# A change to a kernel

A Trainium2 kernel in raw Bass. Each change is traced through the code before it is run; then its result is given, and at the end why.

## The inputs

From the reference program:

~~~python
D_MODEL = 1024
BATCH = 1
SEQ = 256
DEPTH = 2
N_A_LAYERS = DEPTH // 2
N_B_LAYERS = DEPTH - N_A_LAYERS
MIX_W = D_MODEL
MEM_LEN = 256
MEM_HEADS = 4
MEM_HEAD_DIM = 64
MEM_W = MEM_HEADS * MEM_HEAD_DIM
SEQ_MIX_W = MIX_W - MEM_W
HGRN_EXPAND = 128
HGRN_HEADS = SEQ_MIX_W // HGRN_EXPAND
HGRN_DK = HGRN_EXPAND
HGRN_DV = SEQ_MIX_W // HGRN_HEADS
HGRN_CHUNK = 64
SB_HEAD_DIM = 64
SB_HEADS = SEQ_MIX_W // SB_HEAD_DIM
SB_BLOCK = 128
A_IN_W = 4 * SEQ_MIX_W + MEM_W
B_IN_W = SEQ_MIX_W + MEM_W
N_GROUPS = 4
EXPERTS_PER_GROUP = 4
N_EXPERTS = N_GROUPS * EXPERTS_PER_GROUP
TOP_K_IN_GROUP = 2
D_EXPERT = 256
DEEPNORM_ALPHA = (2 * DEPTH) ** 0.25
DEEPNORM_BETA = (8 * DEPTH) ** -0.25
LN_EPS = 1e-5
RMS_EPS = 1e-6
DEPTH_2 = 1
N_MIXERS = 2
N_ATTN_LAYERS = (DEPTH_2 + N_MIXERS - 1) // N_MIXERS
N_SSM_LAYERS = DEPTH_2 // N_MIXERS
ATTN_HEAD_DIM = 64
ATTN_HEADS = D_MODEL // ATTN_HEAD_DIM
Q_BLOCK = 128
SSM_EXPAND = 2
SSM_D_INNER = SSM_EXPAND * D_MODEL
SSM_HEAD_DIM = 64
def setup_inputs(seed=0):
    out = dict(first_inputs(seed))
    for name, value in second_inputs(seed + 1).items():
        if name != "x":
            out[name + "_2"] = value
    return out
def setup_inputs(seed=0):
    import zlib
    import numpy as np
    out = dict(_drawn_inputs(seed))
    spreads = {}
    factors = {'mem': 3.185,
     'a_gnorm': 8.0,
     'w_mem_kv': 3.141,
     'b_group': 8.0,
     'b_router': 8.0,
     'ln_mix_b_2': 2.844,
     'ffn_conv_b_2': 8.0,
     'ln_ffn_b_2': 2.956,
     'ple_b_gate_2': 24.108}
    for name, (base, spread) in spreads.items():
        noise = np.random.default_rng([zlib.crc32(name.encode()), seed]).standard_normal(out[name].shape)
        drawn = base * np.exp(spread * noise) if base else spread * noise
        out[name] = __import__('jax').numpy.asarray(drawn.astype(out[name].dtype))
    for name, factor in factors.items():
        out[name] = (out[name] * factor).astype(out[name].dtype)
    return out
~~~

## The kernel

This version passes the check below. Parts that the changes do not touch are left out, as marked.

~~~python
import math
from contextlib import ExitStack
import concourse.bass as bass
from concourse import mybir
F32 = mybir.dt.float32
F32R = mybir.dt.float32r
I32 = mybir.dt.int32
I8 = mybir.dt.int8
ALU = mybir.AluOpType
ACT = mybir.ActivationFunctionType
AX = mybir.AxisListType.X
P = 128
D = 1024
T = 256
TB = T // P
KC = D // P
SEQ_W = 768
# ... lines 18 to 36 left out
HALF = 2048
RING = 4
# ... lines 39 to 41 left out
_sizes = [("A_Q", 3), ("A_F", 3), ("A_IG", 6), ("A_QM", 1), ("MK0", 1), ("MV0", 1),
# ... lines 43 to 51 left out
SLABS = 3 * RING
# ... lines 53 to 62 left out
GU_AT = [STREAM.index(("G", 2 * _p, 0)) for _p in range(PAIRS)]
DN_AT = [STREAM.index(("D", 2 * _p, 0)) for _p in range(PAIRS)]
def fills(h):
    return h // RING + 1 + (len(STREAM) // SLABS) * sum(h >= AT[e] for e in ("E0", "E1"))
def kept_at(layer, s):
    base = AT[f"E{layer}"]
    if s < RING:
        return "raw", (base + s) % RING
    j, part = divmod(s - RING, 2)
    return ("hi", "lo")[part], (base + j) % RING
def landed_at(layer, n):
    turn, s = divmod(n, SLABS)
    if s >= RING:
        return 32 * (len(STREAM) // SLABS * layer + turn + 1)
    base, slot = AT[f"E{layer}"], (AT[f"E{layer}"] + s) % RING
    return 32 * (sum(h % RING == slot for h in range(base)) + len(STREAM) // SLABS * layer + turn + 1)
def both(n):
    return n - n % 2 + 2
def slab_freed(part, h):
    for layer in range(2):
        j = h - AT[f"E{layer}"]
        if 0 <= j < RING:
            s = {"raw": j, "hi": RING + 2 * j, "lo": RING + 2 * j + 1}[part]
            return len(STREAM) * layer + both(len(STREAM) - SLABS + s)
    return None
# ... lines 88 to 93 stand in the diff
_order = []
def _unit(name, h, n, banks, who):
    UNITS[name] = (h, n, banks, who)
    _order.append(name)
for _j in range(3):
    _unit(f"A_Q{_j}", AT["A_Q"] + _j, 1, [_j], "a")
for _j in range(3):
    _unit(f"A_F{_j}", AT["A_F"] + _j, 1, [(3 + _j) % 4], "v")
for _j, _w in enumerate("aaa"):
# ... lines 103 to 112 left out
for _j, _name in enumerate(("B_K0", "B_Q0", "B_QM", "B_K1", "B_Q1", "B_K2", "B_Q2")):
# ... lines 114 to 123 left out
def drained_by(name, who):
    upto = _order[:_order.index(name) + 1]
    return sum(who in UNITS[u][3] for u in upto)
def free_waits(name):
    i = _order.index(name)
    last = {}
# ... lines 130 to 132 left out
    return sorted({last[b] for b in UNITS[name][2] if b in last}, key=_order.index)
class Tally:
    def __init__(self, eng, sem):
        self.eng, self.sem, self.n, self.dyn = eng, sem, 0, None
# ... lines 137 to 140 left out
    def settle(self, but=0):
        n = self.n - but
        self.eng.wait_ge(self.sem, n if self.dyn is None else self.dyn + n)
# ... lines 144 to 151 left out
def build(nc, a, out, FAST_LIMIT=SLOTS):
    ctx = ExitStack()
    with ctx:
# ... lines 155 to 158 left out
        def over(name, of, shape, dt=F32, at=0):
            return nc.alloc_sbuf_tensor_at(name, shape, dt, offset=starts[of] + 4 * at)
        sems = {}
        def sem(name):
            if name not in sems:
                sems[name] = ctx.enter_context(nc.semaphore(name))
            return sems[name]
        raw = sb("raw", [P, RING, HALF])
        w_hi = sb("w_hi", [P, RING, HALF], F32R)
        w_lo = sb("w_lo", [P, RING, HALF], F32R)
        x_res = sb("x_res", [P, TB, D])
        xt = sb("xt", [P, 2, KC, T], F32R)
        xt_hi, xt_lo = xt[:, 0, :, :], xt[:, 1, :, :]
        mixed = sb("mixed", [P, TB, D])
        gain = sb("gain", [P, 2, D])
        mt_hi = sb("mt_hi", [P, KC, T], F32R)
        mt_lo = sb("mt_lo", [P, KC, T], F32R)
# ... lines 176 to 186 left out
        before = sb("before", [P, P])
# ... lines 188 to 196 left out
        r_w = sb("r_w", [P, 2, KC, 20])
        ln_fm = sb("ln_fm", [P, 2, 2, KC])
# ... lines 199 to 201 left out
        f_w = sb("f_w", [P, KC, 2, 16], F32R)
# ... lines 203 to 217 left out
        hi_as_raw = over("hi_as_raw", "w_hi", [P, RING, HALF])
        lo_as_raw = over("lo_as_raw", "w_lo", [P, RING, HALF])
        x_slots = [over("x_slots0", "mt_hi", [P, KC, T]), over("x_slots1", "mt_lo", [P, KC, T])]
        ht = over("ht", "ht_hi", [P, 2, 2, T])
        y_parts = [[over(f"y_{part}{i}", of, [P, 2, 512], F32R, at) for part, at in (("hi", a0), ("lo", a0 + 1024))]
                   for i, (of, a0) in enumerate((("arena", 2048), ("arena", 4096), ("mixed", 0)))]
        psum = ctx.enter_context(nc.psum_tensor("psum", [P, 8, 512], F32))
        def ar(at, *dims):
            n = 1
            for d in dims:
                n *= d
            v = arena[:, at:at + n]
            if len(dims) == 2:
                v = v.rearrange("p (a b) -> p a b", a=dims[0])
# ... lines 232 to 237 stand in the diff
        x_hi, x_lo = (t[:].rearrange("p (b k) t -> p b (k t)", b=TB) for t in (xt_hi, xt_lo))
        xt_raw = ar(0, KC, T)
        bias_sb, bias_fox = ar(1536, P), ar(1664, P)
        logits_t = ar(8192, T)
        pl_bias = ar(7680, D)
        p_in_t = ar(8704, TB, 256)
        pp = [mem_k[:].rearrange("p l c t -> p (l c t)"), mem_v[:].rearrange("p l m c -> p (l m c)")]
        raw_in = [sem(f"raw_in{i}") for i in range(RING)]
# ... lines 246 to 249 left out
        hi_split = sem("hi_split")
        lo_split = sem("lo_split")
        half_used = sem("half_used")
        drained_a, drained_v = sem("drained_a"), sem("drained_v")
        tr_done, tr_hi, tr_lo = sem("tr_done"), sem("tr_hi"), sem("tr_lo")
# ... lines 255 to 257 left out
        def w_half(h, part):
            return part[:, h % RING, :]
        slab_in = [sem(f"slab_in{i}") for i in range(SLABS - RING)]
        slab_used = sem("slab_used")
        def slab(layer, n):
            part, slot = kept_at(layer, n % SLABS)
            return {"raw": raw, "hi": hi_as_raw, "lo": lo_as_raw}[part][:, slot, :]
        def slab_sem(layer, n):
            part, slot = kept_at(layer, n % SLABS)
            return raw_in[slot] if part == "raw" else slab_in[n % SLABS - RING]
# ... lines 268 to 271 left out
        def _(sp):
            def send(slot, dst_src):
                for dst, src in dst_src:
                    sp.dma_start(dst, src).then_inc(raw_in[slot], 16)
            def fm(w, col):
                v = w.rearrange("(k p) n -> p k n", p=P)[:, :, col:col + 256]
                return lambda r: [(r.rearrange("p (k n) -> p k n", k=8)[:, 4 * i:4 * i + 4, :],
                                   v[:, 4 * i:4 * i + 4, :]) for i in range(2)]
# ... lines 280 to 283 left out
            def tm_rows(w, col, ks):
                v = w.rearrange("(k p) n -> p k n", p=P)[:, :, col:col + 512]
                return lambda r: [(r.rearrange("p (k n) -> p k n", k=4)[:, 2 * i:2 * i + 2, :],
                                   v[:, ks[2 * i]:ks[2 * i] + 2, :]) for i in range(2)]
            def rows(w, chunk):
                v = w.rearrange("(k p) n -> p k n", p=P)[:, chunk:chunk + 2, :]
                return lambda r: [(r.rearrange("p (k n) -> p k n", k=2)[:, i, :], v[:, i, :]) for i in range(2)]
            h = 0
            def put(make):
                nonlocal h
                if h >= RING:
# ... lines 295 to 300 stand in the diff
                base = AT[f"E{layer}"]
                assert h == base
                gate_up = a["gate_up"][layer]
                wd = a["w_down"][layer].rearrange("e (k p) n -> e p k n", p=P)
                for n, (kind, e, half) in enumerate(STREAM):
                    s = n % SLABS
                    if layer == 0 and n == SLABS - 2:
                        sp.wait_ge(sem("counted"), 2)
                    if n >= SLABS:
                        sp.wait_ge(slab_used, len(STREAM) * layer + both(n - SLABS))
                    elif s < RING:
                        sp.wait_ge(lo_split, base - RING + s + 1)
                    else:
                        sp.wait_ge(half_used, base - RING + (s - RING) // 2 + 1)
                    r, landed = slab(layer, n), slab_sem(layer, n)
                    if kind == "G":
                        for i in range(2):
                            cs = slice(HALF // 2 * i, HALF // 2 * i + HALF // 2)
                            sp.dma_start(r[:, cs], gate_up[e, half, :, cs]).then_inc(landed, 16)
                    else:
                        v = r.rearrange("p (k n) -> p k n", k=2)
                        for i in range(2):
                            sp.dma_start(v[:, i, :], wd[e, :, i, :]).then_inc(landed, 16)
            def gains(g, b, n):
                if n:
                    sp.wait_ge(ln_done, 4 * n)
# ... lines 327 to 334 stand in the diff
                    .then_inc(sem(f"x_in{c}"), 16)
                sp.dma_start(*first[c]).then_inc(raw_in[0] if c else sem("first_in"), 16)
# ... lines 337 to 346 stand in the diff
            put(fm(wa, 4 * SEQ_W))
            for half in range(2):
                put(fm(a["w_mem_kv"][0], MEM_W * half))
            put(fm(a["w_mem_kv"][1], MEM_W))
            for layer in range(2):
                if layer:
                    for half in range(2):
                        put(tm(a["w_kv_shared"], SEQ_W, half))
                    put(fm(a["w_kv_shared"], SEQ_W + 512))
                    for j in range(3):
                        put(fm(a["w_kv_shared"], 256 * j))
                        put(fm(a["b_w_in"][0], 256 * j))
                        if j == 0:
                            put(fm(a["b_w_in"][0], SEQ_W))
                    for half in range(2):
                        for j in range(2):
                            put(tm_rows(a["w_o"][1], 512 * j, O_ROWS[1][half]))
                else:
                    for half in range(2):
                        for j in range(2):
                            put(tm(a["w_o"][0], 512 * j, half))
                    put(fm(a["w_mem_kv"][1], 0))
                    sp.wait_ge(sem("mixed_ready"), 4)
                gains(a["ln_mix_g"][layer], a["ln_mix_b"][layer], 2 * layer)
                experts(layer)
            sp.dma_start(p_in_t, a["p_2"][0, 0].rearrange("(b p) d -> p b d", p=P)).then_inc(p_in, 16)
            wc = a["attn_w_in_2"][0]
            for j in range(2):
                for half in range(2):
                    put(tm(wc, 2 * D + 512 * j, half))
            for j in range(4):
                put(fm(wc, 256 * j))
                put(fm(wc, D + 256 * j))
            for half in range(2):
                for j in range(2):
                    put(tm(a["attn_w_out_2"][0], 512 * j, half))
            put(rows(a["ple_w_proj_2"][0], 0))
            gains(a["ln_mix_g_2"][0], a["ln_mix_b_2"][0], 4)
            sp.wait_ge(sem("logits"), 1)
            sp.dma_start(pl_bias, a["ple_b_gate_2"][0].rearrange("(o d) -> o d", o=1).to_broadcast([P, D]))\
                .then_inc(sem("pl_bias_in"), 16)
            wu2 = a["ffn_w_up_2"][0]
            for j in range(FC // 2):
                put(fm(wu2, FFN + 256 * j))
                put(fm(wu2, 256 * j))
            for j in range(FC // 2):
                put(rows(a["ffn_w_down_2"][0], 2 * j))
            gains(a["ln_ffn_g_2"][0], a["ln_ffn_b_2"][0], 5)
            for j in range(2):
                for half in range(2):
                    put(tm(a["ple_w_gate_2"][0], 512 * j, half))
            assert h == HALVES
            out_v = out[0].rearrange("(b p) d -> p b d", p=P)
            for n, (b, at, width) in enumerate(GATE_TILES):
                sp.wait_ge(sem("result"), n + 1)
                cs = slice(at, at + width)
                sp.dma_start(out_v[:, b, cs], x_res[:, b, cs]).then_inc(out_in, 16)
            sp.wait_ge(out_in, 16 * len(GATE_TILES))
# ... lines 405 to 416 left out
        def _(pool):
# ... lines 418 to 447 left out
            pool.nop().then_inc(consts, 1)
# ... lines 449 to 461 left out
            pool.nop().then_inc(consts, 1)
# ... lines 463 to 472 left out
            pool.nop().then_inc(sem("r_sums_in"), 1)
# ... lines 474 to 497 left out
        b_k = ar(1536, 6, T)
        b_qm = ar(3072, 2, T)
        b_s = ar(3584, 2, 2, 384)
        b_a = ar(5120, 2, 2, 384)
        c_q = ar(0, 8, T)
        c_k = ar(2048, 8, T)
        c_f = ar(4096, TB, FOX_HEADS)
        c_c = ar(4128, TB, P)
        c_p = ar(4608, 2, 2, 384)
        c_pt = ar(6144, 2, 2, 384)
        c_rows = perm[:].rearrange("p b t -> p (b t)")[:, 0:384]
        ff_t = ar(0, 2, 512)
        ff_g = ar(1024, 2, 512)
        ff_a = ar(2048, FC, T)
        pl_s = ar(0, 4, 512)
        ex_s = ar(0, 2, 2, 256)
        ex_h = ar(1024, 2, 2, 256)
# ... lines 515 to 521 left out
        def mem_work(layer, h):
            return ar(0 if layer == 0 else 6656, 4, 2, T)[:, h, :, :]
# ... lines 524 to 553 left out
        def small_parts(part):
            return [(f_w[:, :, part, :], small_w[:, 2, 0:128].rearrange("p (k e) -> p k e", k=KC))]
        @block.tensor
        def _(pe):
            def mm(o, l, r, start, stop, skip=False):
                return pe.matmul(o, l, r, start=start, stop=stop, skip_group_check=skip)
# ... lines 560 to 565 left out
                return ((hi, whi), (hi, wlo), (lo, whi))
            def nothing(share):
                pass
            def fm_half(name, xh, xl, s=None, after=nothing):
                h, _, banks, _ = UNITS[name]
                free(name)
                if h:
                    pe.wait_ge(lo_split, h + 1)
# ... lines 574 to 587 stand in the diff
                                  n == 2 * KC - 1 and i == 2, skip=True)
# ... lines 589 to 594 stand in the diff
                    tm256_block(name, b, xh, xl, after)
            def tm256_block(name, b, xh, xl, after=nothing, ks=range(KC)):
                h, _, banks, _ = UNITS[name]
                pe.wait_ge(lo_split, h + 1)
                wh, wl = (w_half(h, w).rearrange("p (k n) -> p k n", k=8) for w in (w_hi, w_lo))
                for k in ks:
                    ts = slice(P * b, P * b + P)
                    for i, (x, w) in enumerate(passes(xh[:, k, ts], xl[:, k, ts], wh[:, k, :], wl[:, k, :])):
                        last = mm(psum[:, banks[0], 256 * b:256 * b + 256], x, w,
                                  b == 0 and k == 0 and i == 0, b == 1 and k == KC - 1 and i == 2, skip=True)
                    if (b, k) == (1, KC - 1):
                        last.then_inc(half_used, 1)
                    after((KC * b + k + 1) / (2 * KC))
            def tm_half(h, half, banks, xh, xl, after=nothing):
                pe.wait_ge(lo_split, h + 1)
                wh, wl = (w_half(h, w).rearrange("p (k n) -> p k n", k=4) for w in (w_hi, w_lo))
                for b in range(TB):
                    for kk in range(4):
                        k = 4 * half + kk
                        ts = slice(P * b, P * b + P)
                        for i, (x, w) in enumerate(passes(xh[:, k, ts], xl[:, k, ts], wh[:, kk, :], wl[:, kk, :])):
                            last = mm(psum[:, banks[b], :], x, w, k == 0 and i == 0, k == KC - 1 and i == 2)
                        if (b, kk) == (1, 3):
                            last.then_inc(half_used, 1)
                        after((4 * b + kk + 1) / 8)
            def tm_block(h, half, b, bank, xh, xl, fresh=True):
                pe.wait_ge(lo_split, h + 1)
                wh, wl = (w_half(h, w).rearrange("p (k n) -> p k n", k=4) for w in (w_hi, w_lo))
                ts = slice(P * b, P * b + P)
                for kk in range(4):
                    k = 4 * half + kk
                    for i, (x, w) in enumerate(passes(xh[:, k, ts], xl[:, k, ts], wh[:, kk, :], wl[:, kk, :])):
                        last = mm(psum[:, bank, :], x, w, fresh and k == 0 and i == 0, k == KC - 1 and i == 2,
                                  skip=True)
                if b:
                    last.then_inc(half_used, 1)
# ... lines 631 to 633 left out
            def mark(banks):
                for bank in banks:
                    mm(psum[:, bank, :], zeros_r[:], zeros_r[:].rearrange("p (o n) -> p o n", o=1)
                       .to_broadcast([P, 4, P]), True, True, skip=True).then_inc(sem("marked"), 1)
            def turn(s, src, chunk0, n=4):
                if s >= 2:
                    pe.wait_ge(tr_lo, s - 1)
                bank = 4 + 2 * (s % 2)
                for c in range(n):
                    for b in range(TB):
                        k = chunk0 + c
                        last = pe.transpose(psum[:, bank + c // 2, T * (c % 2) + P * b:T * (c % 2) + P * b + P],
                                            src[:, b, P * k:P * k + P], ident[:])
                last.then_inc(tr_done, 1)
            def turn_block(s, n, b):
                pe.wait_ge(tr_lo, s)
                for k in range(KC):
                    if k % 4 == 0:
                        pe.wait_ge(ln_done, 4 * n + 2 * b + k // 4 + 1)
                    last = pe.transpose(turned(b)[:, k // 4, k % 4, :], x_res[:, b, P * k:P * k + P], ident[:])
                    if k % 4 == 3:
                        last.then_inc(tr_done, 1)
# ... lines 656 to 659 left out
            def split_ready(s):
                pe.wait_ge(tr_lo, s + 1)
            def turn_p():
# ... lines 663 to 665 left out
                        last = pe.transpose(psum[:, 7, T * c + P * b:T * c + P * b + P],
                                            p_in_t[:, b, P * c:P * c + P], ident[:])
                last.then_inc(tr_done, 1)
            pe.wait_ge(sem("zeros_set"), 1)
            keep_busy(9, 4)
            pe.wait_ge(sem("ident_set"), 1)
            pe.wait_ge(sem("x_in0"), 16)
# ... lines 673 to 682 stand in the diff
            for j in range(3):
                fm_half(f"A_F{j}", xt_hi, xt_lo)
            pe.wait_ge(tr_lo, 4)
            def a_step(st):
                p, i = divmod(st, STEPS)
                if i <= len(LEVELS):
                    pe.wait_ge(sem("x_ready"), decayed(st))
                else:
                    pe.wait_ge(drained_a, drained_by(f"A_Q{p}", "a"))
# ... lines 692 to 709 left out
            for n, h in enumerate(A_HALVES):
# ... lines 711 to 716 left out
                if name.startswith("A_IG"):
                    if h == UNITS[name][0]:
                        free(name)
                    tm_half(h, h - UNITS[name][0], UNITS[name][2], xt_hi, xt_lo, step_after)
                elif name == "A_QM":
                    fm_half(name, xt_hi, xt_lo, None, step_after)
                elif name == "MK0":
                    fm_half(name, mt_hi, mt_lo, None, step_after)
                else:
                    tm256(name, mt_hi, mt_lo, step_after)
            def mem_scores(layer, qm, h, bank):
                rows = slice(64 * (h % 2), 64 * (h % 2) + 64)
# ... lines 729 to 754 left out
            for p in range(3):
                for hh in range(2):
                    h = 2 * p + hh
                    cs = slice(P * h, P * h + P)
# ... lines 759 to 794 left out
            def project_chunks(layer, ks, b, js=(0, 1)):
                at, chunks = (0, B_CHUNK) if layer == 1 else (8, list(range(KC)))
                order = O_ROWS[layer][0] + O_ROWS[layer][1]
                for j in js:
                    for k in ks:
# ... lines 800 to 802 left out
                        pe.wait_ge(lo_split, h + 1)
                        pe.wait_ge(sem("unit_taken"), at + chunks.index(k) + 1)
# ... lines 805 to 810 left out
                        if b and kk == 3:
                            last.then_inc(half_used, 1)
# ... lines 813 to 847 left out
            def experts(layer):
# ... lines 849 to 919 left out
                def close_sums():
                    def part(p, c, b):
# ... lines 922 to 927 left out
                    for c in range(2):
                        part(PAIRS - 1, c, 0).then_inc(sem("moe_done"), 1)
                    part(PAIRS - 1, 0, 1).then_inc(sem("moe_done"), 1)
                    for p in range(PAIRS - HELD, PAIRS - 1):
                        part(p, 1, 1)
                    part(PAIRS - 1, 1, 1).then_inc(sem("moe_done"), 1)
# ... lines 934 to 980 left out
                def hooks(p):
                    g = p // 2
                    def after(k):
                        if k != 2:
                            return
                        if p == 0 and layer == 0:
                            pe.wait_ge(drained_a, drained_by("MK1", "a"))
                        if p == 1:
                            pe.wait_ge(s["perm_out"], 1)
                        if p % 2 == 0:
                            gates_of(g)
                        turn_perm(p)
                        if p == 1:
                            pe.wait_ge(h_ready, pair_of(layer, 1))
                        if p < 2:
                            gather_two(p)
                        else:
                            scatter(p - 2, range(1) if p == PAIRS - 1 else range(TB))
                        if p:
                            pe.wait_ge(s["gates_out"], g + 1)
                            pe.wait_ge(s["perm_out"], p + 1)
                            turn_h(p - 1)
                        if p > 1 and g < GROUPS - 1:
                            gather_two(p)
# ... lines 1005 to 1124 left out
            def middle(u):
# ... lines 1126 to 1131 left out
                for hh in range(2):
                    o, sp = psum[:, slot(u) + hh, :], b_s[:, p % 2, hh, :]
# ... lines 1134 to 1209 left out
            def fox_scores(p):
# ... lines 1211 to 1221 left out
                for hh in range(2):
                    h = 2 * p + hh
                    mm(o[hh][:, 0:384], c_pick[:, h:h + 1].to_broadcast([P, P]), c_rows,
                       False, False, skip=True)
# ... lines 1226 to 1256 left out
            def row_block(h, b, xh, xl, bank, first, last_one):
                pe.wait_ge(lo_split, h + 1)
# ... lines 1259 to 1269 left out
                if b:
                    last.then_inc(half_used, 1)
# ... lines 1272 to 1290 left out
            def up_pair(j, h, i=None):
                for q in range(2):
                    pe.wait_ge(lo_split, h + q + 1 if i is None else i * 4 + (h + q + 1))
# ... lines 1294 to 1301 left out
                    last.then_inc(half_used, 1)
# ... lines 1303 to 1315 left out
            def gate_tile(n, after=nothing):
                b, at, width = GATE_TILES[n]
                ts = slice(P * b, P * b + P)
                o = psum[:, GATE_BANK[n], 0:width]
                for k in range(KC):
                    h = AT["PG"] + 2 * (at // 512) + k // 4
                    if k % 4 == 0:
                        split_ready(SETS["L5"] + 2 * b + k // 4)
                        pe.wait_ge(lo_split, h + 1)
                    ws = slice(at % 512, at % 512 + width)
                    wh, wl = (w_half(h, w).rearrange("p (k n) -> p k n", k=4)[:, k % 4, ws] for w in (w_hi, w_lo))
                    for i, (x, w) in enumerate(passes(xt_hi[:, k, ts], xt_lo[:, k, ts], wh, wl)):
                        last = mm(o, x, w, k == 0 and i == 0 and n < len(GATE_TILES) - 1, k == KC - 1 and i == 2,
                                  skip=True)
                    after(k)
# ... lines 1331 to 1338 left out
            mm(psum[:, GATE_BANK[-1], 0:LAST_WIDTH], ones[0:1, :], pl_bias[0:1, D - LAST_WIDTH:D], True, False, skip=True)
# ... lines 1340 to 1345 left out
        def _(act):
            own = Tally(act, sem("act_own"))
            done = [0]
            def fn(o, i, f, **kw):
                return act.activation(o, i, f, **kw)
            limit = [AT["E0"]]
            def round_to(upto):
                while done[0] < min(upto, limit[0]):
                    h = done[0]
                    act.wait_ge(raw_in[h % RING], 32 * fills(h))
                    if h >= RING:
                        act.wait_ge(half_used, h - RING + 1)
                    if slab_freed("hi", h):
                        act.wait_ge(slab_used, slab_freed("hi", h))
                    fn(w_half(h, w_hi), w_half(h, raw), ACT.Copy).then_inc(hi_split, 1)
                    done[0] += 1
            def used(h):
                round_to(h + 1 + AHEAD)
                act.wait_ge(half_used, h + 1)
            def split_set(s):
                act.wait_ge(tr_done, s + 1)
                dst, c0 = (mt_hi, 4 * (s - 2)) if s in (2, 3) else (xt_hi, 4 * (s % 2))
                fn(dst[:, c0:c0 + 4, :].rearrange("p k t -> p (k t)"),
                   psum[:, 4 + 2 * (s % 2):6 + 2 * (s % 2), :].rearrange("p b n -> p (b n)"), ACT.Copy)\
                    .then_inc(tr_hi, 1)
            def split_block(s, b):
                for c in range(2):
                    act.wait_ge(tr_done, s + 2 * b + c + 1)
                    fn(of_block(xt_hi, b)[:, c, :, :], turned(b)[:, c, :, :], ACT.Copy).then_inc(tr_hi, 1)
            def copy_unit(name, dst, bank, scale=1.0, f=ACT.Copy):
                used(UNITS[name][0] + UNITS[name][1] - 1)
                fn(dst, psum[:, bank, 0:dst.free_size()], f, scale=scale).then_inc(drained_a, 1)
            def set_sum(b, j, alpha):
# ... lines 1379 to 1390 stand in the diff
            act.dma_start(r_bias[:], a["r_bias"].rearrange("(o l) e -> o l e", o=1).to_broadcast([P, 2, 20]))\
                .then_inc(small_in, 16)
            act.dma_start(f_bias[:], a["attn_b_f_2"].to_broadcast([P, 16])).then_inc(small_in, 16)
            act.dma_start(conv[:], a["conv"]).then_inc(small_in, 16)
            act.dma_start(ln_fm[:], a["ln_fm"]).then_inc(small_in, 16)
            act.dma_start(gain[:, 0, 0:SEQ_W], a["a_gnorm"].to_broadcast([P, SEQ_W])).then_inc(gnorm_in, 16)
            round_to(3)
            def pair(v, p):
                return v[:, 2 * p:2 * p + 2, :].rearrange("p h t -> p (h t)")
            for j in range(3):
                copy_unit(f"A_Q{j}", pair(hq, j), UNITS[f"A_Q{j}"][2][0], f=ACT.Silu)
            act.preload_act_table_set("natural_log_exp_and_others")
            split_set(2)
            split_set(3)
            act.wait_ge(small_in, 96)
            for v, w in small_parts(0):
                last = fn(v, w, ACT.Copy)
# ... lines 1408 to 1431 left out
            def a_drain(name):
                if name == "A_IG0":
                    used(UNITS[name][0] + 1)
                    for b in range(TB):
                        last = fn(mixed[:, b, 0:512], psum[:, UNITS[name][2][b], :], ACT.Copy)
                    last.then_inc(drained_a, 1)
                elif name == "A_IG1":
                    used(UNITS[name][0] + 1)
                    for b in range(TB):
                        bank = psum[:, UNITS[name][2][b], :]
                        fn(mixed[:, b, 512:768], bank[:, 0:256], ACT.Copy)
# ... lines 1443 to 1456 left out
            for n, h in enumerate(A_HALVES):
# ... lines 1458 to 1487 left out
            def experts(layer):
# ... lines 1489 to 1500 left out
                def round_x(b):
                    act.wait_ge(ln_done, 8 * layer + 2 * b + 2)
                    act.wait_ge(half_used, AT[f"O{layer}"] + 4)
                    fn(x_hi[:, b, :], x_res[:, b, :], ACT.Copy).then_inc(sem("x_rounded"), 1)
# ... lines 1505 to 1533 left out
                def round_y(p):
                    for c in range(2):
# ... lines 1536 to 1539 left out
                        fn(y_parts[p % 3][0][:, c, :], psum[:, Y_BANK[c], :], ACT.Copy).then_inc(s["y_hi"], 1)
# ... lines 1541 to 1591 left out
            act.wait_ge(half_used, AT["MV1"] + 1)
            fn(mem_v[:, 1, :, :].rearrange("p m c -> p (m c)"), psum[:, 3, :], ACT.Copy).then_inc(drained_a, 1)
# ... lines 1594 to 1607 left out
            def first(u):
# ... lines 1609 to 1630 left out
            def out_high(at, u, chunk):
                act.wait_ge(sem("unit_out"), at + u + 1)
                fn(mt_hi[:, chunk, :], psum[:, slot(u), 0:T], ACT.Copy).then_inc(sem("unit_hi"), 1)
# ... lines 1634 to 1666 left out
            act.wait_ge(tr_done, SETS["p"] + 1)
            fn(ht_hi[:, 0, :, :].rearrange("p k t -> p (k t)"), psum[:, 7, :], ACT.Copy).then_inc(tr_hi, 1)
            act.wait_ge(sem("c_turned"), 1)
            fn(c_rows[:, 0:P], psum[:, 6, 0:P], ACT.Copy)
            fn(c_rows[:, P:384], psum[:, 6, 0:T], ACT.Copy).then_inc(sem("c_split"), 1)
# ... lines 1672 to 1683 left out
            def fox_pt(p):
# ... lines 1685 to 1687 left out
                fn(c_pt[:, p % 2, :, :], psum[:, slot(p):slot(p) + 2, 0:384], ACT.Copy).then_inc(sem("fox_pt"), 1)
# ... lines 1689 to 1720 left out
            act.wait_ge(half_used, AT["PP"] + 1)
            pp_copy(1)
            def ff_pair(j, i=None):
# ... lines 1724 to 1728 left out
                else:
                    hh = h + 3
                    act.wait_ge(raw_in[hh % RING], at(32 * fills(hh), 32))
                    act.wait_ge(half_used, at(hh - RING + 1, 4))
                    fn(w_half(hh, w_hi), w_half(hh, raw), ACT.Copy).then_inc(hi_split, 1)
                    act.wait_ge(half_used, at(h + 1, 4))
# ... lines 1735 to 1748 left out
                else:
                    hh = h + 4
                    act.wait_ge(raw_in[hh % RING], at(32 * fills(hh), 32))
                    act.wait_ge(half_used, at(hh - RING + 1, 4))
                    fn(w_half(hh, w_hi), w_half(hh, raw), ACT.Copy).then_inc(hi_split, 1)
                act.wait_ge(sem("ff_conv"), at(j + 1, 2))
                fn(ff_g[:, j % 2, :], ff_t[:, j % 2, :], ACT.Gelu).then_inc(sem("ff_gelu"), 1)
                act.wait_ge(half_used, at(h + 2, 4))
# ... lines 1757 to 1763 left out
            def row_round(j):
                if j >= 4:
                    act.wait_ge(half_used, AT["DN"] + j - 3)
                q = 2 * (j % 4)
                fn(mt_hi[:, q:q + 2, :].rearrange("p k t -> p (k t)"), ff_a[:, 2 * j:2 * j + 2, :]
                   .rearrange("p k t -> p (k t)"), ACT.Copy).then_inc(sem("fa_hi"), 1)
# ... lines 1770 to 1785 left out
            for n, (b, at, width) in enumerate(GATE_TILES):
# ... lines 1787 to 1794 left out
        def _(dve):
            own = Tally(dve, sem("dve_own"))
            done = [0]
            def split_half(h, up):
                dve.wait_ge(hi_split, up)
                return dve.tensor_tensor(w_half(h, w_lo), w_half(h, raw), w_half(h, w_hi).bitcast(F32),
                                         ALU.subtract).then_inc(lo_split, 1)
            limit = [AT["E0"]]
            def split_to(upto):
                while done[0] < min(upto, limit[0]):
                    h = done[0]
                    if h >= RING:
                        dve.wait_ge(half_used, h - RING + 1)
# ... lines 1808 to 1811 left out
            def used(h, ahead=AHEAD):
                split_to(h + 1 + ahead)
                dve.wait_ge(half_used, h + 1)
            def rest(o, whole, hi):
                return dve.tensor_tensor(o, whole, hi.bitcast(F32), ALU.subtract)
            def split_set(s):
                dve.wait_ge(tr_hi, s + 1)
                if s in (2, 3):
                    hi, lo, c0 = mt_hi, mt_lo, 4 * (s - 2)
                else:
                    hi, lo, c0 = xt_hi, xt_lo, 4 * (s % 2)
                flat = "p k t -> p (k t)"
                rest(lo[:, c0:c0 + 4, :].rearrange(flat),
                     psum[:, 4 + 2 * (s % 2):6 + 2 * (s % 2), :].rearrange("p b n -> p (b n)"),
                     hi[:, c0:c0 + 4, :].rearrange(flat)).then_inc(tr_lo, 1)
            def split_block(s, b):
                for c in range(2):
                    dve.wait_ge(tr_hi, s + 2 * b + c + 1)
                    rest(of_block(xt_lo, b)[:, c, :, :], turned(b)[:, c, :, :], of_block(xt_hi, b)[:, c, :, :])\
                        .then_inc(tr_lo, 1)
            def copy_unit(name, dst, bank, scale=None, ahead=AHEAD):
                used(UNITS[name][0] + UNITS[name][1] - 1, ahead)
                src = psum[:, bank, 0:dst.free_size()]
                if scale is None:
                    ins = dve.tensor_copy(dst, src)
                else:
                    ins = dve.tensor_scalar(dst, src, scale, None, ALU.mult)
                ins.then_inc(drained_v, 1)
            def pair(v, p):
                return v[:, 2 * p:2 * p + 2, :].rearrange("p h t -> p (h t)")
            dve.wait_ge(consts, 1)
# ... lines 1843 to 1854 stand in the diff
                .then_inc(sem("both_ready"), 1)
            own.link(dve.tensor_tensor(c_pick[:], ident[:, 0:16], ident[:, 32:48], ALU.add))
            dve.tensor_scalar(c_pick[:], c_pick[:].bitcast(F32), -1.0, None, ALU.mult)\
                .then_inc(sem("pick_ready"), 1)
            split_to(AT["A_F"] + 3)
            split_set(2)
            split_set(3)
            dve.wait_ge(small_h, 1)
            for (lo, whole), (hi, _) in zip(small_parts(1), small_parts(0)):
                last = rest(lo, whole, hi)
            last.then_inc(small_l, 1)
            def forget(j):
                if j:
                    dve.wait_ge(sem("g_ready"), j)
                dve.wait_ge(half_used, AT["A_F"] + j + 1)
# ... lines 1870 to 1908 left out
            def a_scale(st):
# ... lines 1910 to 1914 left out
                dve.wait_ge(drained_a, drained_by(f"A_Q{p}", "a"))
                x, q, k = hX[:, st % 3, :], hq[:, 2 * p:2 * p + 2, :], hk[:, 2 * p:2 * p + 2, :]
                if i == len(LEVELS):
                    x3 = x.rearrange("p (h t) -> p h t", h=2)
                    lo, up = slice(0, P), slice(P, T)
# ... lines 1920 to 1958 left out
            for n, h in enumerate(A_HALVES):
# ... lines 1960 to 1966 left out
                if 3 * n < N_STEPS <= 3 * n + 3:
                    dve.wait_ge(drained_a, drained_by("A_IG2", "a"))
                    dve.wait_ge(gnorm_in, 16)
                    dve.tensor_tensor(hg[:], hg[:], gain[:, 0, 0:SEQ_W].rearrange("p (o n) -> p o n", o=1)
                                      .to_broadcast([P, TB, SEQ_W]), ALU.mult).then_inc(sem("gate_ready"), 1)
# ... lines 1972 to 2023 left out
            def norm(n, eps, ready, then, between=0, upto=0, scaled=0):
                first = 3 + 2 * n
# ... lines 2026 to 2035 left out
                def shift(b):
                    dve.wait_ge(rstd_ready, first + b + 1)
# ... lines 2038 to 2061 left out
            def projected(layer):
                def ready(b, c=0):
# ... lines 2064 to 2067 left out
                    else:
                        dve.wait_ge(half_used, h + 4)
# ... lines 2070 to 2079 left out
            def mix_norm(layer):
                n, ready = 2 * layer, projected(layer)
                sum_seen = sem("sum_seen")
                def measure(b):
                    for c in range(2):
                        dve.bn_stats(stats[:, b, c, :], psum[:, 2 * b + c, :]).then_inc(sum_seen, 1)
                    dve.nop().then_inc(drained_v, 1)
# ... lines 2087 to 2108 left out
                def rest_x(b):
                    dve.wait_ge(sem("x_rounded"), 2 * layer + b + 1)
                    rest(x_lo[:, b, :], x_res[:, b, :], x_hi[:, b, :]).then_inc(sem("x_rest"), 1)
# ... lines 2112 to 2137 left out
            def choose(layer):
# ... lines 2139 to 2150 left out
                dve.nop().then_inc(sem("chosen"), 1)
# ... lines 2152 to 2162 left out
            def weigh(layer):
# ... lines 2164 to 2174 left out
                dve.nop().then_inc(sem("gated"), 1)
# ... lines 2176 to 2263 left out
            def out_low(at, u, chunk):
                dve.wait_ge(sem("unit_hi"), at + u + 1)
                rest(mt_lo[:, chunk, :], psum[:, slot(u), 0:T], mt_hi[:, chunk, :]).then_inc(sem("unit_taken"), 1)
# ... lines 2267 to 2309 left out
            rest(c_rows[32:48, P:384], psum[32:48, 6, 0:T], c_rows[32:48, P:384]).then_inc(sem("c_split"), 1)
            dve.wait_ge(tr_hi, SETS["p"] + 1)
            rest(ht_lo[:, 0, :, :].rearrange("p k t -> p (k t)"), psum[:, 7, :],
                 ht_hi[:, 0, :, :].rearrange("p k t -> p (k t)")).then_inc(tr_lo, 1)
# ... lines 2314 to 2348 left out
            def ff_pair(j, i=None):
# ... lines 2350 to 2357 left out
                else:
                    hh = h + 3
                    dve.wait_ge(half_used, at(hh - RING + 1, 4))
# ... lines 2361 to 2376 left out
                if i is None:
                    split_to(h + 2 + AHEAD)
                    dve.wait_ge(half_used, h + 2)
                else:
                    hh = h + 4
                    dve.wait_ge(half_used, at(hh - RING + 1, 4))
                    split_half(hh, at(hh + 1, 4))
                    dve.wait_ge(half_used, at(h + 2, 4))
# ... lines 2385 to 2388 left out
                fa = ff_a[:, 2 * j:2 * j + 2, :] if i is None else ff_a[:, bass.ds(i * 4 + 2 * j, 2), :]
# ... lines 2390 to 2392 left out
            dve.nop().then_inc(sem("ff_free"), 2)
# ... lines 2394 to 2400 left out
            def row_rest(j):
                dve.wait_ge(sem("fa_hi"), j + 1)
                q = 2 * (j % 4)
                rest(mt_lo[:, q:q + 2, :].rearrange("p k t -> p (k t)"),
# ... lines 2405 to 2414 left out
            def downed(b, c):
                if b == 0:
                    dve.wait_ge(sem("down_b0"), 1)
                else:
                    dve.wait_ge(half_used, AT["DN"] + FC // 2)
            norm(5, LN_EPS, downed, then=SETS["L5"], between=AT["PG"] + 3, scaled=HALVES)
            dve.wait_ge(sem("pl_bias_in"), 16)
            def gate_sum(n):
                b, at, width = GATE_TILES[n]
                cs = slice(at % 512, at % 512 + width)
# ... lines 2425 to 2427 left out
            def gate_out(n):
                b, at, width = GATE_TILES[n]
                cs = slice(at, at + width)
# ... lines 2431 to 2433 left out
                dve.tensor_tensor(x_res[:, b, cs], x_res[:, b, cs], s, ALU.add).then_inc(sem("result"), 1)
# ... lines 2435 to 2439 left out
_FULL = ["x", "mem", "a_w_in", "a_gnorm", "b_w_in", "w_kv_shared", "w_mem_kv", "w_o", "ln_mix_g", "ln_mix_b",
         "ln_ffn_g", "ln_ffn_b", "w_down", "p_2", "attn_w_in_2", "attn_b_f_2", "attn_w_out_2",
         "ln_mix_g_2", "ln_mix_b_2", "ffn_w_up_2", "ffn_w_down_2", "ln_ffn_g_2", "ln_ffn_b_2", "ple_w_proj_2",
         "ple_w_gate_2", "ple_b_gate_2"]
def kernel(**inputs):
    import numpy as np
    import concourse.bacc as bacc
    from concourse import mybir as mb
    from concourse.bass_utils import run_bass_kernel_spmd
    arrays = {n: np.ascontiguousarray(inputs[n]) for n in _FULL}
# ... lines 2450 to 2455 stand in the diff
    router = [np.concatenate([np.asarray(inputs["w_group"][l]), np.asarray(inputs["w_router"][l])], axis=1)
              for l in range(2)]
    arrays["r_weights"] = np.ascontiguousarray(np.stack([by_row(r) for r in router], axis=1))
    mix = np.stack([np.asarray(inputs["ln_mix_g"]), np.asarray(inputs["ln_mix_b"])], axis=1)
    arrays["ln_fm"] = np.ascontiguousarray(mix.reshape(2, 2, 8, 128).transpose(3, 0, 1, 2))
    arrays["r_bias"] = np.concatenate([np.asarray(inputs["b_group"]), np.asarray(inputs["b_router"])], axis=1)
    arrays["f_weights"] = by_row(np.asarray(inputs["attn_w_in_2"])[0][:, 3 * 1024:])
    taps = np.concatenate([np.asarray(inputs["ffn_conv_w_2"])[0], np.asarray(inputs["ffn_conv_b_2"])], axis=0)
    arrays["conv"] = np.ascontiguousarray(taps.reshape(4, 22, 128).transpose(2, 0, 1))
    nc = bacc.Bacc("TRN2", target_bir_lowering=False, num_devices=1, dynamic_dma_scratch_size=1024)
    a, named = {}, {}
    for name, v in arrays.items():
        named[f"in_{name}"] = v
        a[name] = nc.dram_tensor(f"in_{name}", v.shape, mb.dt.from_np(v.dtype), kind="ExternalInput").ap()
    out = nc.dram_tensor("out_0", (1, 256, 1024), mb.dt.from_np(np.dtype("float32")), kind="ExternalOutput").ap()
# ... lines 2471 to 2473 left out
~~~

## The check

Each version is built for the chip and then run in the instruction-level simulator with its race detector on. The run must end, and the outputs must be finite and agree with the reference within bounds. A version can fail by a data race, a semaphore race, a deadlock, NaN or inf, wrong values, a read of memory that it has not written, or a refusal by the build. The simulator fills memory that was never written with NaN and refuses most reads of bytes that still belong to an earlier tile. The race detector takes semaphore waits and drains, with what follows from them, as order. Queue order serves between TensorE's matmuls and transposes, except in the row-tile case below; on another engine it does not order a compute instruction's write after an earlier compute instruction's read, whatever the distance. It also counts as data races, when nothing orders them, two engines on one PSUM bank and 32-partition quadrant, reads included; two matmuls from different row tiles of one tiling mode into one bank and quadrant; and two Pool instructions in which different Q7 cores both read or both write the same 16 partitions, the cores being counted from each operand's start partition. A wait on an engine's compute instruction covers its earlier compute instructions. Most reads of SBUF or PSUM bytes last written under another tensor's name are refused, padding included.

## Change 1, to the kernel above

~~~diff
--- before.py
+++ after.py
@@ -88,6 +88,7 @@
 GATE_TILES = [(0, 0, 512), (0, 512, 512), (1, 0, 512), (1, 512, 256), (1, 768, 256)]
 GATE_BANK = [0, 1, 2, 3, 5]
 LAST_WIDTH = GATE_TILES[-1][2]
+NATIVE = [0]
 SETS = {"x": 0, "mem": 2, "O0": 4, "L1": 6, "L3": 10, "p": 14, "L4": 15, "L5": 19}
 O_ROWS = {1: ((0, 1, 6, 7), (2, 3, 4, 5)), 2: ((0, 1, 2, 3), (4, 5, 6, 7))}
 UNITS = {}
@@ -232,6 +233,7 @@
             elif len(dims) == 3:
                 v = v.rearrange("p (a b c) -> p a b c", a=dims[0], b=dims[1])
             return v
+        xf_plain = ar(3072, KC, T)
         small_w = ar(7680, 3, 160)
         r_beta = ar(8192, 2, KC, 20)
         r_part = ar(8512, 2, 4, 20)
@@ -295,6 +297,8 @@
                     sp.wait_ge(lo_split, h - RING + 1)
                 if slab_freed("raw", h):
                     sp.wait_ge(slab_used, slab_freed("raw", h))
+                if h - RING in NATIVE:
+                    sp.wait_ge(sem("native_used"), NATIVE.index(h - RING) + 1)
                 send(h % RING, make(raw[:, h % RING, :]))
                 h += 1
             def experts(layer):
@@ -327,8 +331,11 @@
                 for i, v in enumerate((g, b)):
                     sp.dma_start(gain[:, i, :], v.rearrange("(o d) -> o d", o=1).to_broadcast([P, D]))\
                         .then_inc(gain_in, 16)
+            def laid(w):
+                return lambda r: [(r[:, HALF // 2 * i:HALF // 2 * i + HALF // 2], w[:, HALF // 2 * i:HALF // 2 * i + HALF // 2])
+                                  for i in range(2)]
             wa = a["a_w_in"][0]
-            first = fm(wa, 0)(raw[:, 0, :])
+            first = laid(a["a_first"][0])(raw[:, 0, :])
             for c in range(2):
                 cs = slice(512 * c, 512 * c + 512)
                 sp.dma_start(x_res[:, :, cs], a["x"][0].rearrange("(b p) d -> p b d", p=P)[:, :, cs])\
@@ -337,10 +344,10 @@
             sp.nop().then_inc(raw_in[0], 16)
             h = 1
             for j in range(1, 3):
-                put(fm(wa, 256 * j))
+                put(laid(a["a_first"][j]))
             sp.dma_start(mixed[:], a["mem"][0].rearrange("(b p) d -> p b d", p=P)).then_inc(mem_in, 16)
             for j in range(3):
-                put(fm(wa, SEQ_W + 256 * j))
+                put(laid(a["a_first"][3 + j]))
             for j in range(3):
                 for half in range(2):
                     put(tm(wa, 2 * SEQ_W + 512 * j, half))
@@ -574,14 +581,7 @@
                 fm_products(h, banks[0], xh, xl, s, after)
             def fm_products(h, bank, xh, xl, s=None, after=nothing):
                 wh, wl = (w_half(h, w).rearrange("p (k n) -> p k n", k=8) for w in (w_hi, w_lo))
-                order = [(c, k) for c in range(2) for k in range(KC)]
-                if s is not None:
-                    order.sort(key=lambda v: v[1] // 4)
-                for n, (c, k) in enumerate(order):
-                    if s is not None and c == 0 and k % 4 == 0:
-                        if h == 0:
-                            pe.wait_ge(*((sem("first_lo"), 1) if k == 0 else (lo_split, 1)))
-                        split_ready(s + k // 4)
+                for n, (c, k) in enumerate([(c, k) for c in range(2) for k in range(KC)]):
                     ws = slice(P * c, P * c + P)
                     for i, (x, w) in enumerate(passes(xh[:, k, :], xl[:, k, :], wh[:, k, ws], wl[:, k, ws])):
                         last = mm(psum[:, bank, T * c:T * c + T], w, x, n == 0 and i == 0,
@@ -589,6 +589,19 @@
                     if n == 2 * KC - 1:
                         last.then_inc(half_used, 1)
                     after((n + 1) / (2 * KC))
+            def fm_native(bank, after):
+                w = raw[:, 0, :].rearrange("p (k n) -> p k n", k=8)
+                for part in range(2):
+                    pe.wait_ge(raw_in[0] if part else sem("first_in"), 32 if part else 16)
+                    pe.wait_ge(sem("plain_in"), part + 1)
+                    for n in range(KC):
+                        c, k = n // 4, 4 * part + n % 4
+                        last = mm(psum[:, bank, T * c:T * c + T], w[:, k, P * c:P * c + P], xf_plain[:, k, :],
+                                  part == 0 and n == 0, part == 1 and n == KC - 1, skip=True)
+                        if part == 1 and n == KC - 1:
+                            last.then_inc(half_used, 1)
+                        after(part, n)
+                pe.nop().then_inc(sem("native_used"), 1)
             def tm256(name, xh, xl, after=nothing):
                 free(name)
                 for b in range(TB):
@@ -673,10 +686,14 @@
             turn(0, x_res, 0)
             keep_busy(3, 0)
             pe.wait_ge(consts, 1)
-            pe.wait_ge(sem("x_in1"), 16)
-            turn(1, x_res, 4)
-            for j in range(3):
-                fm_half(f"A_Q{j}", xt_hi, xt_lo, 0)
+            def turn_rest(part, n):
+                if part == 0 and n == 2:
+                    pe.wait_ge(sem("x_in1"), 16)
+                    turn(1, x_res, 4)
+            fm_native(0, turn_rest)
+            split_ready(1)
+            for j in range(1, 3):
+                fm_half(f"A_Q{j}", xt_hi, xt_lo)
             pe.wait_ge(mem_in, 16)
             turn(2, mixed, 0)
             turn(3, mixed, 4)
@@ -1379,12 +1396,16 @@
                 fn(psum[:, 2 * b + j, :], x_res[:, b, 512 * j:512 * j + 512], ACT.Copy, scale=alpha)\
                     .then_inc(sem("sums_set"), 1)
             act.preload_act_table_set("silu_and_others")
-            split_set(0)
-            act.wait_ge(sem("first_in"), 16)
-            fn(w_hi[:, 0, 0:HALF // 2], raw[:, 0, 0:HALF // 2], ACT.Copy).then_inc(sem("first_hi"), 1)
-            split_set(1)
-            act.wait_ge(raw_in[0], 32)
-            fn(w_hi[:, 0, HALF // 2:], raw[:, 0, HALF // 2:], ACT.Copy).then_inc(hi_split, 1)
+            flat = "p k t -> p (k t)"
+            for part in range(2):
+                ks = slice(4 * part, 4 * part + 4)
+                act.wait_ge(tr_done, part + 1)
+                fn(xf_plain[:, ks, :].rearrange(flat),
+                   psum[:, 4 + 2 * part:6 + 2 * part, :].rearrange("p b n -> p (b n)"), ACT.Copy)\
+                    .then_inc(sem("plain_in"), 1)
+                act.wait_ge(sem("plain_in"), part + 1)
+                fn(xt_hi[:, ks, :].rearrange(flat), xf_plain[:, ks, :].rearrange(flat), ACT.Copy).then_inc(tr_hi, 1)
+            act.nop().then_inc(hi_split, 1)
             done[0] = 1
             act.dma_start(small_w[:, 0:2, :], a["r_weights"]).then_inc(small_in, 16)
             act.dma_start(small_w[:, 2, 0:128], a["f_weights"]).then_inc(small_in, 16)
@@ -1843,12 +1864,13 @@
             dve.tensor_copy(ident_r[:], ident[:])
             dve.tensor_copy(bias_sb_r[:], bias_sb[:])
             dve.tensor_copy(bias_fox_r[:], bias_fox[:]).then_inc(consts_r, 1)
-            split_set(0)
-            dve.wait_ge(sem("first_hi"), 1)
-            rest(w_lo[:, 0, 0:HALF // 2], raw[:, 0, 0:HALF // 2], w_hi[:, 0, 0:HALF // 2]).then_inc(sem("first_lo"), 1)
-            split_set(1)
-            dve.wait_ge(hi_split, 1)
-            rest(w_lo[:, 0, HALF // 2:], raw[:, 0, HALF // 2:], w_hi[:, 0, HALF // 2:]).then_inc(lo_split, 1)
+            flat = "p k t -> p (k t)"
+            for part in range(2):
+                ks = slice(4 * part, 4 * part + 4)
+                dve.wait_ge(tr_hi, part + 1)
+                rest(xt_lo[:, ks, :].rearrange(flat), xf_plain[:, ks, :].rearrange(flat),
+                     xt_hi[:, ks, :].rearrange(flat)).then_inc(tr_lo, 1)
+            dve.nop().then_inc(lo_split, 1)
             done[0] = 1
             split_to(3)
             dve.tensor_tensor(f_both[0:32, :], ident[0:32, 0:16], ident[0:32, 16:32], ALU.add)\
@@ -2450,6 +2472,8 @@
     def by_row(w):
         n = w.shape[-1]
         return np.ascontiguousarray(np.asarray(w).reshape(8, 128, n).transpose(1, 0, 2).reshape(128, 8 * n))
+    first = np.asarray(inputs["a_w_in"])[0][:, 0:1536].reshape(8, 128, 6, 256).transpose(2, 1, 0, 3)
+    arrays["a_first"] = np.ascontiguousarray(first).reshape(6, 128, 2048)
     both = np.stack([np.asarray(inputs["w_gate"]), np.asarray(inputs["w_up"])], axis=3)
     both = both.reshape(2, 16, 2, 4, 128, 512).transpose(0, 1, 2, 4, 3, 5)
     arrays["gate_up"] = np.ascontiguousarray(both).reshape(2, 16, 2, 128, 2048)
~~~

### Trace

1. The diff, hunk by hunk.
 - Constant `NATIVE = [0]`.
 - `xf_plain = ar(3072, KC, T)`, arena words 3072 to 5119.
 - `put` gains a wait on `native_used`.
 - `laid` loads contiguous halves of `a_first`; `first` and the puts for A_Q and A_F use it.
 - `fm_products` loses its ordering by `s` and the waits inside it.
 - `fm_native` is added: bank 0, plain F32 operands, waits on `first_in`, `raw_in[0]`, `plain_in`; increments `half_used` and `native_used`.
 - PE start: `turn(1)` moves into a callback, then `split_ready(1)`.
 - ACT writes `xf_plain` and `xt_hi`; a nop increments `hi_split`.
 - DVE writes `xt_lo`; a nop increments `lo_split`.
 - The host builds `a_first`.

2. Host layout. Columns 0 to 1535 of the 1024-row weight are reshaped to (k 8, p 128, j 6, n 256) and transposed to (j, p, k, n), giving [6, 128, 2048] with element k*256+n. The old `fm` placed row k*128+p, column n at r[p, k*256+n]. For j = 0..2 the columns start at 256j. For 3+j they start at 768+256j, which is `SEQ_W + 256 * j`. Both agree. The name is put in `arrays` before the loop that makes the DRAM tensors.

3. Does each weight half arrive before use? `laid` sends columns 0:1024 (k 0..3), then 1024:2048 (k 4..7). In part 0, PE waits `first_in` 16 and reads k = 0..3. In part 1 it waits `raw_in[0]` 32. That semaphore receives 16 from the SP nop and 16 from the second DMA, so 32 needs the whole DMA. The next increments of `raw_in[0]` come from h = 4, which is issued after `native_used`, which follows the PE wait. Both data and semaphore are ordered.

4. Accumulation in bank 0. Part 0: n = 0..3 gives c 0, k 0..3; n = 4..7 gives c 1, k 0..3. Part 1 gives k 4..7 for both. Only part 0, n 0 starts. By the Trainium skill on PSUM, it clears the bank's bits, so c 1 k 0 finds clear bits in columns 256 to 511 and overwrites; later products add. `stop` falls on part 1, n 7. The output [128, 256] matches lhsT [128, 128] and rhs [128, 256], both F32 in SBUF. All 16 products enter once. `keep_busy(3, 0)` precedes on the same queue, and A_Q0, the first unit, has no earlier unit to free its bank.

5. Can the callback deadlock? At part 0, n 2 PE waits `x_in1` and runs `turn(1, x_res, 4)` into banks 6 and 7, which raises `tr_done` to 2. ACT part 0 needs only `tr_done` 1, raised by `turn(0)`; ACT part 1 needs 2. PE part 1 needs `plain_in` 2, which ACT gives after that. None of these ACT steps needs `half_used`. There is no cycle. The transposes use other banks, so the open group in bank 0 is untouched.

6. ACT's copies. `turn` lays chunk c at bank + c//2, column 256*(c%2)+128*b, so two banks flattened give (k t) for four chunks. Part 0 reads banks 4 and 5 into k 0..3, part 1 reads 6 and 7 into k 4..7. ACT then waits `plain_in` part+1 before rereading its own output, which closes the same-engine read after write. `xt_hi` takes the rounded copy and `tr_hi` rises to 1, then 2.

7. DVE's `rest` waits `tr_hi` part+1 and reads `xf_plain` and `xt_hi`, both complete by then. The values equal the old residual. PE takes `split_ready(1)`, that is `tr_lo` 2, before A_Q1; this covers all eight chunks.

8. Is PSUM reused too early? `turn(2)` waits `tr_lo` 1 and overwrites banks 4 and 5. ACT's only read of them preceded `tr_hi` 1, which preceded `tr_lo` 1. `turn(3)` waits 2 for banks 6 and 7. Since DVE no longer reads these banks for sets 0 and 1, the chain is complete.

9. Counts. `hi_split` gets 1 from the nop, then 2 from h = 1, matching `split_to(3)`. `lo_split` likewise, and `fm_half` for h = 1 waits 2. `half_used` becomes 1 at the end of `fm_native`. The removed writes of `w_hi` and `w_lo` slot 0 have no reader left, because A_Q0 reads `raw` directly.

10. Can SP refill `raw` slot 0 under the matmuls? At h = 4, `lo_split` 1 no longer speaks for the reader, so the new wait `native_used` 1 must. It is raised by `pe.nop()`. The Trainium skill on PSUM warns that on silicon a trailing nop may increment before a matmul completes. The check's stated rule is that a wait on an engine's compute instruction covers its earlier compute instructions, and that rule orders all sixteen native products before the DMA. The check is made in the simulator, so this closes under its rule, though only there. ACT's rounding of h = 4 further waits `raw_in[0]` 64 and `half_used` 1.

11. Who else uses arena words 3072 to 5119? The printed early views are `bias_sb` and `bias_fox` at 1536 to 1791 and `small_w`, `r_beta` and `r_part` from 7680. `b_qm`, `b_s`, `c_k` and the expert `y_parts` overlap but come much later. `xf_plain` is written through the arena's own name, so the reads are of the same tensor. Early views such as `hq` and `hk` are declared in omitted lines. `forget(j)` waits for an A_F `half_used`, past every reader of `xf_plain`.

12. Does any other caller lose waits by the removed `s` branch? Printed callers pass `None` or omit it, apart from the old A_Q loop. Calls in omitted lines cannot be tested. Semaphores balance: two removed, two added.

13. Weighing. Values, counts and the start-up chain close. The riskiest new access is the DMA into `raw[:, 0, :]` at h = 4, closed by `sp.wait_ge(sem("native_used"), ...)` together with the check's completion rule. What remains is the unseen early arena users and any unseen caller that passes `s`. The forecast is that the version should pass.

Verdict before the run: it passes the check (chance of passing: 73 in 100).

### Result

The version failed with a data race.

~~~text
RaceCondition: Single-core race (core 0)
WRITE(raw) without proper synchronization with prior op READ(raw) which is PE instruction #32, but this WRITE is only synchronized with PE instructions through #31. The current op is SDMA packets on HWDGE queue of SP (qSPDynamicHW) engines 0,1,2,3,4,5,6,7,8,9,10,11,12,13,14,15 (#11 on engine 0).
Prior Instruction I-824 :  PE Matmult out=[dt.float32@psum_set:[[4096, 128], [1, 256]]] in=[dt.float32@arena_set+3840:[[9216, 128], [1, 256]], dt.float32@raw_set+768:[[8192, 128], [1, 128]]] start_tensor_calc=False stop_tensor_calc=False tile_size=(128, 128) tile_position=(0, 0) 
Current Instruction I-77 :  SP DMACopy wait:S[native_used]>=1 out=[dt.float32@raw_set:[[8192, 128], [1, 1024]]] in=[dt.float32@in_a_first_set+1048576:[[2048, 128], [1, 1024]]] queue=qSPDynamicHW mode=Copy oob_is_err=True cce_op=AluOpType.bypass single_packet=False ant_dge_precooked=True  update:S[raw_in0]+=16
~~~

## Trying a fix

The DMA that refills `raw` slot 0 is from `a_first[4]` (1048576 = 4 * 262144), so `h` is 4. The unprotected read is PE #32: arena word 3840 is 3072 + 768 and `raw` offset 768, the product of c 0, k 3. Step 10 rested on `pe.nop()`, which the change added to raise `native_used`. A nop does not wait for matmuls to complete, so that wait orders none of them. The order through #31 likely comes from `turn(1, x_res, 4)`, called after n 2, through `tr_done`, `tr_hi` and `lo_split`. The repair can make SP wait on a matmul's own increment. The last native product already raises `half_used` to 1, so SP can wait for that and the nop can go. The new `hi_split` and `lo_split` nops guard no slot 0 data.

~~~diff
--- before.py
+++ after.py
@@ -299,5 +299,5 @@
                     sp.wait_ge(slab_used, slab_freed("raw", h))
                 if h - RING in NATIVE:
-                    sp.wait_ge(sem("native_used"), NATIVE.index(h - RING) + 1)
+                    sp.wait_ge(half_used, h - RING + 1)
                 send(h % RING, make(raw[:, h % RING, :]))
                 h += 1
@@ -602,5 +602,4 @@
                             last.then_inc(half_used, 1)
                         after(part, n)
-                pe.nop().then_inc(sem("native_used"), 1)
             def tm256(name, xh, xl, after=nothing):
                 free(name)
~~~

At `h` 4 SP waits for `half_used` 1, raised by the sixteenth native product on completion, which covers the earlier fifteen. PE raises it without needing the refill, so no cycle arises, and the count is unchanged. PE's own wait for `raw_in[0]` 32 also comes before the refill's increments. The remaining risk is a hidden early user of the `xf_plain` words, above all one released by `half_used` 1 before DVE has read part 1. Chance of passing: 84 in 100.

The patched version passed the check.

The run confirms that waiting on `half_used` removes the race, in the simulator, as the patched version was not run on a chip. It cures the fault and keeps the native products; only the refill now waits for the last of them. The risk seen in hidden users of the `xf_plain` words did not show. One correction: "so that wait orders none of them" is too strong, since #31 lies past the first three native products.

## Why change 1 failed

The deciding rule is on the Trainium skill's PSUM page: a nop is a sequencer instruction, and its increment can fire while earlier matmuls are dispatched but still in flight. Before the change PE read only `w_hi` and `w_lo` for slot 0; ACT and DVE read `raw`, and their real operations led to `lo_split`. A chip could be harmed too, since the DMA may overwrite weights still being read.

The trace in hindsight. Step 10 went wrong. It quoted the skill's warning about a trailing nop, then closed with "that rule orders all sixteen native products before the DMA". It assumed that "a wait on an engine's compute instruction covers its earlier compute instructions" extends to a nop, which the engine's datapath does not execute. It also took the warning to matter on silicon alone, while the message shows the checker drawing the same distinction.

The printed code offered the contrast: `last.then_inc(half_used, 1)` sits on the final matmul, while `native_used` sits on the nop behind it. Walking back from the nop to the last PE result that another engine had waited for leads to `turn(1)`. The first three native products are then covered, and the rest of part 0 and all of part 1 are not.

Step 13 repeated the error by naming `native_used` as the closing line. Step 3 is sound on arrival of the weights, but does not show that their readers have finished. The patched version passed, so the race hid no second fault that the check finds.

To carry over. When a change lets an engine read a DMA-filled buffer directly, check that the refill waits, itself or through another engine, on an increment carried by the last reading instruction, by a later instruction that the same engine's datapath executes, or by a drain behind it. A semaphore raised by a nop behind it proves only what that engine had already waited to see completed or had drained.
